# A change to a kernel

A Trainium2 kernel in Tile. Each change is traced through the code before it is run; then its result is given, and at the end why.

## The inputs

From the reference program:

~~~python
D_MODEL = 1024
BATCH = 1
SEQ = 2048
DEPTH = 1
DEC_BATCH = 8
DEC_SEQ = 16
PAST_LEN = 512
CHUNK = 64
HEAD_DIM = 64
N_FOX = 6
N_RWKV = 6
N_MEM = 4
W_FOX = N_FOX * HEAD_DIM
W_RWKV = N_RWKV * HEAD_DIM
W_MEM = N_MEM * HEAD_DIM
D_MIX = W_FOX + W_RWKV + W_MEM
N_MEM_TOK = 256
LORA_W = 32
LORA_A = 32
Q_BLOCK = 128
NORM_EPS = 1e-6
GN_EPS = 64e-5
FOX_COLS = 4 * W_FOX + N_FOX
RWKV_COLS = 4 * W_RWKV + LORA_W + LORA_A
MEM_COLS = 2 * W_MEM
N_IN = FOX_COLS + RWKV_COLS + MEM_COLS
kernel_name = "fox_rwkv7_memxattn_streaming_step"
_drawn_inputs = setup_inputs
def setup_inputs(seed: int = 0) -> dict:
    key = jax.random.key(seed)
    ks = iter(jax.random.split(key, 48))
    def nrm(shape, s=1.0):
        return s * jax.random.normal(next(ks), shape, jnp.float32)
    def gain(shape):
        return 1.0 + 0.05 * nrm(shape)
    return {
        "x_prompt": nrm((BATCH, SEQ, D_MODEL)),
        "x_sample": nrm((DEC_BATCH, DEC_SEQ, D_MODEL)),
        "mem_prompt": nrm((BATCH, N_MEM_TOK, D_MODEL)),
        "cache_fox_k": nrm((DEPTH, DEC_BATCH, PAST_LEN, N_FOX, HEAD_DIM)),
        "cache_fox_v": nrm((DEPTH, DEC_BATCH, PAST_LEN, N_FOX, HEAD_DIM)),
        "cache_fox_logf": jax.nn.log_sigmoid(2.0 + nrm((DEPTH, DEC_BATCH, PAST_LEN, N_FOX))),
        "cache_mem_k": nrm((DEPTH, DEC_BATCH, N_MEM_TOK, N_MEM, HEAD_DIM)),
        "cache_mem_v": nrm((DEPTH, DEC_BATCH, N_MEM_TOK, N_MEM, HEAD_DIM)),
        "state_rwkv": nrm((DEPTH, DEC_BATCH, N_RWKV, HEAD_DIM, HEAD_DIM), 0.3),
        "state_rwkv_shift": nrm((DEPTH, DEC_BATCH, 1, RWKV_COLS)),
        "norm_g": gain((DEPTH, D_MODEL)),
        "w_in": nrm((DEPTH, D_MODEL, N_IN), D_MODEL ** -0.5),
        "fox_q_g": gain((DEPTH, HEAD_DIM)),
        "fox_k_g": gain((DEPTH, HEAD_DIM)),
        "fox_b_f": 2.0 + 0.1 * nrm((DEPTH, N_FOX)),
        "rwkv_mu": jax.random.uniform(next(ks), (DEPTH, RWKV_COLS), jnp.float32, 0.1, 0.9),
        "rwkv_w0": -0.5 + 0.5 * nrm((DEPTH, W_RWKV)),
        "rwkv_w_up": nrm((DEPTH, LORA_W, W_RWKV), 0.3 * LORA_W ** -0.5),
        "rwkv_a0": 0.1 * nrm((DEPTH, W_RWKV)),
        "rwkv_a_up": nrm((DEPTH, LORA_A, W_RWKV), 0.5 * LORA_A ** -0.5),
        "rwkv_k_k": 0.85 + 0.05 * nrm((DEPTH, W_RWKV)),
        "rwkv_k_a": gain((DEPTH, W_RWKV)),
        "rwkv_r_k": 0.1 * nrm((DEPTH, W_RWKV)),
        "rwkv_gn_w": gain((DEPTH, W_RWKV)),
        "rwkv_gn_b": 0.01 * nrm((DEPTH, W_RWKV)),
        "mem_norm_g": gain((DEPTH, D_MODEL)),
        "w_mem_kv": nrm((DEPTH, D_MODEL, 2 * W_MEM), D_MODEL ** -0.5),
        "mem_q_g": gain((DEPTH, HEAD_DIM)),
        "mem_k_g": gain((DEPTH, HEAD_DIM)),
        "w_out": nrm((DEPTH, D_MIX, D_MODEL), D_MIX ** -0.5),
    }
def setup_inputs(seed=0):
    import zlib
    import numpy as np
    out = dict(_drawn_inputs(seed))
    spreads = {}
    factors = {'cache_fox_logf': 3.513,
     'fox_q_g': 21.475,
     'rwkv_k_k': 89.248,
     'rwkv_gn_w': 4.286,
     'rwkv_gn_b': 34.599,
     'mem_q_g': 21.369}
    for name, (base, spread) in spreads.items():
        noise = np.random.default_rng([zlib.crc32(name.encode()), seed]).standard_normal(out[name].shape)
        drawn = base * np.exp(spread * noise) if base else spread * noise
        out[name] = __import__('jax').numpy.asarray(drawn.astype(out[name].dtype))
    for name, factor in factors.items():
        out[name] = (out[name] * factor).astype(out[name].dtype)
    return out
~~~

## The kernel

This version passes the check below. Parts that the changes do not touch are left out, as marked.

~~~python
import collections
import math
from contextlib import ExitStack
import concourse.bass as bass
import concourse.tile as tile
from concourse import mybir
from concourse._compat import with_exitstack
F32 = mybir.dt.float32
F32R = mybir.dt.float32r
BF16 = mybir.dt.bfloat16
AF = mybir.ActivationFunctionType
ALU = mybir.AluOpType
AX = mybir.AxisListType
D = 1024
KC = 8
XKB = 8
# ... lines 17 to 23 left out
WRAW, WHL = 2, 4
# ... lines 25 to 29 left out
TP = 2048
NT = 2176
NTT = 17
FQ, FK, FV, FG = 0, 384, 768, 1158
RW = 1542
LORA = RW + 1152
RG = RW + 1216
MQ, MG = 3142, 3398
EPS = 1e-6
# ... lines 39 to 41 left out
V_G, V_MG, V_MU, V_W0, V_A0, V_KK, V_KA, V_RK, V_GNW, V_GNB = 0, 8, 16, 29, 32, 35, 38, 41, 44, 47
NV = 50
@with_exitstack
def kernel_body(ctx: ExitStack, tc: tile.TileContext, I: dict, O: dict):
    nc = tc.nc
    V, S, G, PE, SY = nc.vector, nc.scalar, nc.gpsimd, nc.tensor, nc.sync
    VG = G if VGP else V
    def mm(out, lhsT, rhs, start=True, stop=True):
        PE.matmul(out, lhsT, rhs, start=start, stop=stop, skip_group_check=True)
    def tt(e, out, a, b, op):
        e.tensor_tensor(out=out, in0=a, in1=b, op=op)
    def stt(out, a, s, b, op0, op1):
        V.scalar_tensor_tensor(out=out, in0=a, scalar=s, in1=b, op0=op0, op1=op1)
    def ts(e, out, a, s1, s2, op0, op1):
        e.tensor_scalar(out=out, in0=a, scalar1=s1, scalar2=s2, op0=op0, op1=op1)
# ... lines 57 to 60 left out
    M, A_, SUB, MAX = ALU.mult, ALU.add, ALU.subtract, ALU.max
    pools = _Pools(tc)
    dram = pools(ctx, "dram", space=bass.MemoryType.DRAM)
    def dt(name, shape, dtype=F32, bufs=1, tag=None):
        return dram.tile(shape, dtype, tag=tag or name, name=name, bufs=bufs)
# ... lines 66 to 69 left out
    fg_d = dt("fg_d", [384, NT])
    mg_d = dt("mg_d", [256, NT])
# ... lines 72 to 74 left out
    def ct(name, shape, dtype=F32):
        return cp.tile(shape, dtype, tag=name, name=name)
    ident = ct("ident", [128, 128])
    SY.dma_start(ident, I["ident"])
    vec = ct("vec", [128, NV])
    SY.dma_start(vec, I["vec"])
    gains = ct("gains", [128, 2, 64])
    bf_b = ct("bf_b", [128, 6])
# ... lines 83 to 86 left out
    fl = ct("fl", [128, NTT, 6])
    ncn_c = ct("ncn", [128, 6])
    nck = ct("nck", [128, 6, 16])
    off = ct("off", [128, 16, 6])
    one1 = ct("one1", [128, 1])
# ... lines 92 to 96 left out
    def rsqrt_small(out, ssum, n, scale, eps):
        ts(V, out, ssum, scale, eps, M, A_)
        tt(G, out, out, mhalf[:, :n], ALU.pow)
    with ExitStack() as p1:
        c1 = pools(p1, "c1")
        rv = pools(p1, "rv")
        sm = pools(p1, "sm", bufs=2)
        ce = pools(p1, "ce")
        rw = pools(p1, "rw")
        xs_ = pools(p1, "xs")
        ws = pools(p1, "ws", bufs=WHL)
        def c1t(name, shape, dtype=F32, pool=c1):
            return pool.tile(shape, dtype, tag=name, name=name)
# ... lines 110 to 118 left out
        for dst, src, s1, s2 in ((HW0, V_W0, 0.5, 0.0), (HA0, V_A0, 0.5, 0.0), (NKK, V_KK, -1.0, 0.0),
                                 (HKK, V_KK, 0.5, 0.0), (HKA, V_KA, 0.5, 0.0), (OHKA, V_KA, -0.5, 1.0),
                                 (GW5, V_GNW, 0.5, 0.0), (GB5, V_GNB, 0.5, 0.0)):
# ... lines 122 to 132 left out
        AR0 = [c1t(f"AR0_{j}", [128, 2, 512], F32, ce) for j in range(2)]
# ... lines 134 to 143 left out
        pj = pools(p1, "pj", bufs=3, space=bass.MemoryType.PSUM)
        pg = pools(p1, "pg", bufs=2, space=bass.MemoryType.PSUM)
        ps = pools(p1, "ps", space=bass.MemoryType.PSUM)
        split = {}
        def wd_load(*parts, src="w_in"):
            where, n = [], 0
            for c0, w in parts:
                if where and where[-1][0] + where[-1][1] == c0:
                    where[-1][1] += w
                else:
                    where.append([c0, w, n])
                n += w
            key = (src, *parts)
            kept = split.get(key)
            if kept is None and src == "w_in":
                split[key] = dt(f"w{len(split)}_d", [256, 8 * n])
            hl = [[], []]
            for j, k0 in enumerate(range(0, KC, 4)):
                both = ws.tile([128, 2, 4, 256], F32R, tag="hl", name="w")
                flat = both.rearrange("p a k c -> p (a k c)")[:, :8 * n]
                hi, lo = (flat[:, 4 * n * a:4 * n * (a + 1)].rearrange("p (k c) -> p k c", c=n) for a in range(2))
                if kept is not None:
                    SY.dma_start(flat.bitcast(F32), kept[128 * j:128 * j + 128])
                else:
                    raw = ws.tile([128, 4, 256], F32, tag="w", name="wraw", bufs=WRAW)[:, :, :n]
                    for c0, w, o in where:
                        SY.dma_start(raw[:, :, o:o + w], I[src][128 * k0:128 * (k0 + 4), c0:c0 + w].rearrange("(k p) c -> p k c", p=128))
                    S.copy(hi, raw)
                    tt(G, lo, raw, hi.bitcast(F32), SUB)
                    if key in split:
                        SY.dma_start(split[key][128 * j:128 * j + 128], flat.bitcast(F32))
                hl[0].append(hi)
                hl[1].append(lo)
            return hl
        def proj_d(hl, c, m, xk, off, n):
            out = pj.tile([128, 512], F32, tag="pj", name="pjd")
            for k in range(KC):
# ... lines 181 to 261 stand in the diff
                if it == 3:
                    S.copy(sho[:m, ci, 8:9], out[:m, npr - 1:npr])
                if off + n > 512:
                    sp = out[:m, npr:n].rearrange("p (s t) -> p s t", t=16)
                    S.copy(sho[:m, ci, 0:8], sp[:, :, 15])
                    xss = (rv if key in "gv" else rw).tile([128, 128], F32, tag="xssk" if key == "l" else "xss" + key, name="xss" + key, bufs=3)
                    x3 = xss[:m, :].rearrange("p (s t) -> p s t", t=16)
                    S.activation(x3[:, :, 1:16], sp[:, :, 0:15], AF.Identity, scale=mu)
                    G.tensor_copy(x3[:, :, 0], shp[:m, ci, :])
                    stt(x3, sp, om, x3, M, A_)
# ... lines 272 to 290 stand in the diff
                for j in range(2):
                    tmp = rw.tile([32, 512], F32, tag=("e1", "e3")[j], name="ltmp")[:, :n]
                    S.activation(tmp, src[32 * j:32 * j + 32, :n], AF.Identity if j else AF.Tanh)
                    hi = LW[0:32, j, off:off + n]
                    V.tensor_copy(hi, tmp)
                    V.tensor_copy(LW[64:96, j, off:off + n], hi.bitcast(F32))
                    tt(V, LW[32:64, j, off:off + n], tmp, hi.bitcast(F32), SUB)
        state = {"n": 0}
        quarters = [(0, 0), (1, 1), (0, 1), (1, 0)]
        def at(h, a=0):
            return slice(64 * (h ^ a), 64 * (h ^ a) + 64)
        def per_head(sq, nt):
            pss = ps.tile([128, 512], F32, tag="ra", name="pss")
            for t in range(nt):
                for j in range(2):
                    mm(pss[64 * j:64 * j + 64, t:t + nt + 1:nt], sq[:, 128 * t + 64 * j:128 * t + 64 * j + 64],
                       bones[:, 0:128:64].bitcast(F32))
            r = sm.tile([128, 8], F32, tag="inv", name="inv")[:, :2 * nt]
            V.tensor_copy(r, pss[:, :2 * nt])
            return r
        def spread(out, r, nt):
            n = 2 * nt
            pt = ps.tile([128, 512], F32, tag="ra", name="spt")
            PE.transpose(pt[0:n, 0:128], r, ident)
            rr = sm.tile([8, 128], F32, tag="spr", name="spr", bufs=1)[:n]
# ... lines 316 to 320 left out
        def rwkv_in(p, k, r, v, g, sample, tok0):
# ... lines 322 to 329 left out
            t_ = {}
            for nm in ("e1", "e2", "e3", "e5"):
                t_[nm] = rw.tile([128, 512], F32, tag=nm, name=nm)[:, :n]
# ... lines 333 to 338 left out
            zw = ps.tile([128, 512], F32, tag="ra", name="zw")
            mm(zw[:, :n], WUP[:, 0, 128 * p:128 * (p + 1)], LW[:, 0, lo_:lo_ + n])
            S.activation(e1, zw[:, :n], AF.Tanh, bias=col(HW0), scale=0.5)
            za = ps.tile([128, 512], F32, tag="ra", name="za")
# ... lines 343 to 362 left out
            bk = rv.tile([128, 8, 2, 64], F32, tag="bk", name="bk")
# ... lines 364 to 367 left out
            gm = rv.tile([128, 2, 8, 128], F32, tag="gm", name="gm", bufs=2)
# ... lines 369 to 377 left out
            pbn = ps.tile([128, 512], F32, tag="ra", name="pbn")
# ... lines 379 to 408 left out
        def rwkv_mid(p, sample, n, nch, tok0, ar, xtb, xd, gm, wc, gt, bv, bk, v):
# ... lines 410 to 453 left out
            bt = rv.tile([128, 2, 8, 64], F32, tag="bt", name="bt")
            two = rv.tile([128, 2, 1024], F32, tag="su", name="su")
# ... lines 456 to 465 left out
            turn = lambda to, src, h: mm(to, src, ident[at(h), at(h)])
# ... lines 467 to 494 left out
        def rwkv_scan(p, sample, n, nch, tok0, ar, xtb, gm, bt, wc, gt, bv, su):
            ch3 = lambda ap: ap.rearrange("p (c t) -> p c t", t=64)
            if sample:
# ... lines 498 to 501 left out
                for c in range(nch):
# ... lines 503 to 506 left out
                    pb = sm.tile([128, 64], F32, tag="pb", name="pb_")
# ... lines 508 to 562 left out
            for c in range(8):
                states.append(cur)
                mm(pS[:, c, :], AD[:, c, :], cur, start=False)
                dst = st[:, c, :]
# ... lines 567 to 571 left out
            G.tensor_copy(ST[:, p, :], cur)
            return p, sample, n, nch, tok0, gt, bv, py, None
        def rwkv_out(p, sample, n, nch, tok0, gt, bv, py, so):
            nt = n // 128
            two = rv.tile([128, 2, 512], F32, tag="bt", name="yd")
            ysb, sq = two[:, 0, :n], two[:, 1, :n]
# ... lines 578 to 580 left out
            S.activation(sq, yc, AF.Square)
            S.copy(ysb, yc)
            r = per_head(sq, nt)
            rsqrt_small(r, r, 2 * nt, 1.0 / 64, GN_EPS)
            spread(sq, r, nt)
            stt(ysb, ysb, vh[:, GW5 + p:GW5 + p + 1], sq, M, M)
            stt(bv, bv, vh[:, GB5 + p:GB5 + p + 1], ysb, A_, A_)
            tt(V, bv, bv, gt, M)
            SY.dma_start(o_d[384 + 128 * p:384 + 128 * (p + 1), tok0:tok0 + n], bv)
            if sample:
                for c in range(2):
                    pt = pg.tile([128, 512], F32, tag="gr", bufs=2, name="pst")
                    for s in range(4):
                        PE.transpose(pt[0:64, 128 * s:128 * s + 128], so[:, c, s, :], ident)
                    sst = rv.tile([64, 4, 2, 64], F32, tag="gm", name="sst", bufs=2)
# ... lines 596 to 608 stand in the diff
        def targets(what, t, nt):
            if what in "KV":
                return [rows(x, t, nt) for x in ((mk_d, O["mk_p"]) if what == "K" else (mv_d, O["mv_p"]))]
            r = [rows({"q": q_d, "k": k_d, "v": v_d, "m": mq_d}[what], t, nt)]
            if what in "kv":
                r.append(rows(O[f"f{what}_s"], 0, 1) if t == 16 else rows(O[f"f{what}_p"], t, nt))
            return r
        def normed(o_, whats):
            nt, nh = o_.shape[1], o_.shape[2]
            sq = sm.tile([128, 8, 64], F32, tag="nsq", name="nsq", bufs=1)[:, :nt * nh]
            s4 = sq.rearrange("p (t h) d -> p t h d", h=nh)
            S.activation(s4, o_, AF.Square)
            r_ = sm.tile([128, 8], F32, tag="nr", name="nr")[:, :nt * nh]
            V.tensor_reduce(out=r_, in_=sq, op=A_, axis=AX.X)
            rsqrt_small(r_, r_, nt * nh, 1.0 / 64, EPS)
            tt(V, s4, o_, bc(r_.rearrange("p (t h) -> p t h", h=nh), [128, nt, nh, 64]), M)
            if len(set(whats)) == 1:
                whats = whats[:1]
            n = nh // len(whats)
# ... lines 628 to 639 stand in the diff
            spans_ = [(0, 2, parts[0])] if len(parts) == 2 and parts[1] == (whats[0], parts[0][1] + 128) else [
                (j, 1, x) for j, x in enumerate(parts)]
            for j, m, (w, c) in spans_:
                for dst in targets(w, t0, nt):
                    SY.dma_start(dst[:, :, c:c + 128 * m], o_[:, :, 128 * j:128 * (j + m)])
# ... lines 645 to 652 stand in the diff
                for t in range(m):
# ... lines 654 to 674 stand in the diff
                th = sm.tile([128, 512], F32, tag="gth", name="gth")[:, :nb]
                S.activation(th, out[:, :nb], AF.Tanh, scale=0.5)
                stt(th, th, 1.0, out[:, :nb], A_, M)
# ... lines 678 to 695 stand in the diff
                raw = xs_.tile([128, 512], F32, tag="xraw", name="craw", bufs=3)[:, :src.shape[1]]
                SY.dma_start(raw, src)
                S.copy(dst, raw)
            stt(centre, bones.bitcast(F32), -1.0 / 64, ident, M, A_)
            SY.dma_start(seqm, I["seqm"])
            SY.dma_start(first16, I["first16"])
            for j, n in enumerate(("w_up", "a_up")):
                raw = xs_.tile([128, 512], F32, tag="xraw", name="uraw", bufs=3)[0:32, 0:384]
                SY.dma_start(raw, I[n])
                S.copy(WUP[0:32, j, :], raw)
                S.copy(WUP[32:64, j, :], WUP[0:32, j, :].bitcast(F32))
                tt(V, WUP[64:96, j, :], raw, WUP[0:32, j, :].bitcast(F32), SUB)
        def forget():
            tri = sm.tile([128, 2, 128], F32, tag="nsq", name="tri", bufs=1)
            SY.dma_start(tri, I["tri"])
            tl = sm.tile([128, 512], F32, tag="gth", name="forget")
            lf, *w = (tl[:, 102 * j:102 * j + 102] for j in range(4))
            flf = fl.rearrange("p t h -> p (t h)")
            ts(V, w[0], flf, -1.0, None, M, ALU.bypass)
            tt(V, w[0], w[0], flf, MAX)
            S.activation(w[0], w[0], AF.Exp, scale=-1.0)
            ts(V, w[1], w[0], 1.0, 2.0, M, A_)
# ... lines 718 to 720 left out
            ts(V, w[2], w[1], 1.0 / 17, None, M, ALU.bypass)
# ... lines 722 to 729 left out
            pc = ps.tile([128, 512], F32, tag="ra", name="pc")
# ... lines 731 to 741 left out
            pn = ps.tile([128, 512], F32, tag="ra", name="pn")
# ... lines 743 to 746 left out
            on = sm.tile([96, 128], F32, tag="nsq", name="on", bufs=1)
# ... lines 748 to 751 left out
        def memory_x():
            tiles = [rw.tile([128, 2, 256], F32R, tag=t_, name="xm") for t_ in ("e1", "e2", "e3", "e5", "xsk", "xsr")]
            tiles.append(rv.tile([128, 2, 256], F32R, tag="xsg", name="xm", bufs=2))
            tiles.append(rv.tile([128, 2, 256], F32R, tag="bv", name="xm", bufs=2))
            memx.extend(prep_x(0, 256, I["mem"], I["memT"], V_MG, tiles))
        def last_columns():
            V.memset(sho[64:128, 12, :], 0.0)
            for c0 in range(0, 13, 4):
                cn = min(4, 13 - c0)
                pt = ps.tile([128, 512], F32, tag="ra", name="psh")
                for c in range(cn):
                    PE.transpose(pt[0:9, 128 * c:128 * c + 128], sho[:, c0 + c, :], ident)
                shr = sm.tile([128, 512], F32, tag="gth", name="shr")[0:9]
                S.copy(shr[:, :128 * cn], pt[0:9, :128 * cn])
                for a, m, to in (((0, 512, 512 * (c0 // 4)),), ((0, 512, 512),), ((0, 128, 1024), (128, 384, 1216)),
                                 ((0, 64, 1152),))[c0 // 4]:
                    for src, rr in ((O["rh_s"], slice(0, 8)), (O["rh_p"], slice(8, 9))):
                        SY.dma_start(src[:, to:to + m], shr[rr, a:a + m])
        waiting, scanned, scols = [], [], []
        def finish():
            if waiting:
                scanned.append(rwkv_scan(*rwkv_mid(*waiting.pop())))
        def output():
            while scanned:
                rwkv_out(*scanned.pop())
        for it in range(4):
            samp = it == 0
# ... lines 779 to 803 stand in the diff
                if (it, p) in SAMP:
                    output()
                    finish()
                    q = SAMP.index((it, p))
                    waiting.append(rwkv_in(q, *scols[q], True, TP))
                if (it, p) == (3, 2):
                    last_columns()
                mine = others[CUT[it][p]:CUT[it][p + 1]]
                for j, f in enumerate(mine):
                    if j == min(OUT, len(mine) - 1):
                        output()
                    if it == 3 and p == 2:
                        if j == FIN:
                            finish()
                        if j == MX:
                            memory_x()
                        if j >= len(mine) - 2:
# ... lines 821 to 827 stand in the diff
        for p in range(3):
            PE.transpose(pt[0:64, 128 * p:128 * p + 128], ST[:, p, :], ident)
        sst = rv.tile([64, 6, 64], F32, tag="gm", name="sstp", bufs=2)
        S.copy(sst, pt[0:64, 0:384].rearrange("p (h k) -> p h k", k=64))
        SY.dma_start(O["rs_p"].rearrange("h v k -> v h k"), sst)
    with ExitStack() as p2:
        lt = pools(p2, "lt", bufs=2)
        c2 = pools(p2, "c2")
        def c2t(name, shape, dtype=F32):
            return c2.tile(shape, dtype, tag=name, name=name)
        wk = pools(p2, "wk", bufs=2)
# ... lines 839 to 847 left out
        SY.dma_start(negm, I["negm"])
        NB = c2t("NB", [128, 4, 6, 16])
        for qb in range(4):
            tt(V, NB[:, qb], nck, bc(off[:, 4 * qb, :], [128, 6, 16]), A_)
# ... lines 852 to 872 left out
        def split_keys(k1, k2, src, n):
            src = src[:, :n]
# ... lines 875 to 878 left out
        def turned_in(src, n):
            t_ = c2.tile([128, 4, 128], F32, tag="tok", name="tok", bufs=3)[:, :n // 128]
            SY.dma_start(t_, src.rearrange("(t p) c -> p t c", p=128))
            pt = qa.tile([128, 512], F32, tag="pt", bufs=PTB, name="pt")
# ... lines 883 to 885 left out
        def values_in(vt, vsrc, nt):
            t_ = c2.tile([128, 4, 2, 64], F32, tag="tok", name="vtok", bufs=3)[:, :nt]
# ... lines 888 to 911 left out
        def mem_keys(U, hp):
            cs = slice(128 * hp, 128 * hp + 128)
            def step():
# ... lines 915 to 924 left out
        def queries(U, q, qsrc, qb, hp, fox):
# ... lines 926 to 928 left out
            def load():
# ... lines 930 to 937 left out
                for h in range(2):
                    src = pt[64 * h:64 * h + 64]
# ... lines 940 to 947 left out
                      qa.tile([128, 512], F32, tag="pt", bufs=PTB, name="pm"))
# ... lines 949 to 974 left out
                pr = qa.tile([128, 512], F32, tag="pt", bufs=PTB, name="pr")
# ... lines 976 to 988 left out
        def attend(U, q, qb, hp, fox, gsrc, dst):
# ... lines 990 to 1034 left out
            def step(i):
# ... lines 1036 to 1039 left out
            def ending():
                rb, gt = (lt.tile([128, 512], F32, tag=t_, name=t_, bufs=1) for t_ in ("rb2", "gt"))
# ... lines 1042 to 1046 left out
            def sums():
# ... lines 1048 to 1053 left out
                R["rb"] = lt.tile([128, 512], F32, tag="rb2", name="rb2", bufs=1)
# ... lines 1055 to 1063 left out
        def sample(fox, hp):
# ... lines 1065 to 1083 left out
                pt = qa.tile([128, 512], F32, tag="pt", bufs=PTB, name="pt3")
# ... lines 1085 to 1088 left out
            def masked(h):
                rr = slice(64 * h, 64 * h + 64)
                D = R["D", h] = big("sD")
# ... lines 1092 to 1128 left out
            def turn(h):
                PT = R["PT", h] = R["D", h][:, 1280:1920].rearrange("p (a b) -> p a b", b=128)
                for g0 in range(0, nall // 128, 4):
                    gn = min(4, nall // 128 - g0)
                    pt = qa.tile([128, 512], F32, tag="pt", bufs=PTB, name="pt3b")
                    for t in range(gn):
                        PE.transpose(pt[:, 128 * t:128 * t + 128], R["sb"][:, 128 * (g0 + t):128 * (g0 + t) + 128], ident)
                    S.copy(PT[:, g0:g0 + gn, :], pt[:, :128 * gn].rearrange("p (a b) -> p a b", b=128))
            def values():
                po = qa.tile([128, 512], F32, tag="pt", bufs=PTB, name="po3")
# ... lines 1139 to 1162 left out
        def out_weights(ks):
            W = {}
# ... lines 1165 to 1188 left out
                py = qa.tile([128, 512], F32, tag="pt", bufs=PTB, name="py")
# ... lines 1190 to 1212 left out
                ohs["held"] = hl = lt.tile([128, 2, 5, 128], F32R, tag="oh", name="oh")[:, :, 0:4]
# ... lines 1214 to 1219 left out
                py = qa.tile([128, 512], F32, tag="pt", bufs=PTB, name="py")
# ... lines 1221 to 1232 left out
        for hp in range(2):
            U = {}
# ... lines 1235 to 1242 left out
        W0, first = out_weights((3, 4, 5))
# ... lines 1244 to 1254 left out
        for hp in range(3):
            U = {}
# ... lines 1257 to 1262 left out
        at, mix = 0, []
# ... lines 1264 to 1268 left out
        for j, (_, main, nend) in enumerate(units):
# ... lines 1270 to 1282 left out
        held, last = project_last(W, U)
# ... lines 1284 to 1286 left out
        mix.sort(key=lambda x: x[:3])
# ... lines 1288 to 1293 left out
_TICK = 10240 / 3
# ... lines 1295 to 1305 left out
    def __call__(self, ctx, name, bufs=1, space=None):
# ... lines 1307 to 1314 left out
    for _, k in dims[1:]:
        n *= k
    return n
def _columns(off, dims, memo={}):
    key = (off, tuple(map(tuple, dims)))
    if key not in memo:
        at = [off]
# ... lines 1322 to 1388 left out
        wide = sum(k > 1 and "SB" in space(a) for k, a in zip(sizes, ins))
# ... lines 1390 to 1417 left out
    history, deps, tiles, tile = {}, [], [], {}
# ... lines 1419 to 1439 left out
    ins, eng, cost, deps, tiles, tile = prog
# ... lines 1441 to 1482 left out
        self.shape, self.free, self.base, self.last, self.turned, self.cells = None, {}, 0, -1e9, -1e9, {}
# ... lines 1484 to 1496 left out
        s, _ = self.starts(c, ready)
# ... lines 1498 to 1507 left out
        t0, t1 = s / _TICK, (s + max(own, 1)) / _TICK
# ... lines 1509 to 1513 left out
        self.ins, self.eng, self.cost, deps, tiles, self.tile = prog
# ... lines 1515 to 1518 left out
        self.before = before = [sorted({node[j] for k in m for j in deps[k]} - {x}) for x, m in enumerate(nodes)]
# ... lines 1520 to 1522 left out
        self.queue, self.uses, self.left, first = {}, {}, {}, {}
# ... lines 1524 to 1535 left out
        self.after = [sorted({q for n in used[x] for q in over.get(pool[n], ())}) for x in range(count)]
        self.spent = [self.length([self.cost[k] for k in m], e) for m, e in zip(nodes, of)]
        self.below, gate = [0] * count, {}
# ... lines 1539 to 1558 left out
        at, rank = 0, []
# ... lines 1560 to 1562 left out
        first = min(x for x in range(self.count) for n in self.used[x] if self.pool[n].startswith("c2"))
# ... lines 1564 to 1566 left out
def _schedule(p, rank, stay, loose=()):
# ... lines 1568 to 1572 left out
    array, held = _Array(), {"DVE": [], "Pool": []}
# ... lines 1574 to 1594 left out
    while len(order) < count:
# ... lines 1596 to 1598 left out
        for e, xs in cand.items():
# ... lines 1600 to 1617 left out
        _, _, x, e, s, r = best
# ... lines 1619 to 1642 left out
        else:
            wait = 0
            if e == "DVE" and c.shares:
                wait = max([b - s for a, b, z in held["Pool"][-4:] if a < s < b and (c.two or z.reads)], default=0)
            elif e == "Pool":
                wait = max([b - s for a, b, z in held["DVE"][-4:] if a < s < b and (z.two or c.reads)], default=0)
            free[e], end[x] = s + wait + c.own, s + wait + c.time
            if e == "Pool" or c.shares and e == "DVE":
                held[e].append((s + wait, free[e], c))
# ... lines 1652 to 1671 left out
        for j, at in why[x]:
# ... lines 1673 to 1681 left out
        for _ in range(_AGAIN):
# ... lines 1683 to 1685 left out
    _, start = min(found, key=lambda x: x[0])
    at = {}
# ... lines 1688 to 1690 left out
    out, part = [], []
# ... lines 1692 to 1737 left out
    cols = [a["norm_g"][0].reshape(8, 128).T, a["mem_norm_g"][0].reshape(8, 128).T,
            shift_cols(a["rwkv_mu"])[:, :, 0]]
# ... lines 1740 to 1748 left out
    it, tt = np.meshgrid(i % 64, i % 64, indexing="ij")
# ... lines 1750 to 1766 left out
def _build(arrays):
# ... lines 1768 to 1770 left out
    ins = {n[3:]: nc.dram_tensor(n, v.shape, _mybir.dt.from_np(v.dtype), kind="ExternalInput").ap()
# ... lines 1772 to 1782 left out
~~~

## The check

Each version is built for the chip and then run in the instruction-level simulator with its race detector on. The run must end, and the outputs must be finite and agree with the reference within bounds. A version can fail by a data race, a semaphore race, a deadlock, NaN or inf, wrong values, a read of memory that it has not written, or a refusal by the build. The simulator fills memory that was never written with NaN and refuses most reads of bytes that still belong to an earlier tile. Tile gives a tile its slot at its first write; tiles of one tag take their slots in the order in which the code first writes them, while other ready work may be reordered; a deadlock over slots is found when the kernel is built. The race detector takes semaphore waits and drains, with what follows from them, as order. Queue order serves between TensorE's matmuls and transposes, except in the row-tile case below; on another engine it does not order a compute instruction's write after an earlier compute instruction's read, whatever the distance. It also counts as data races, when nothing orders them, two engines on one PSUM bank and 32-partition quadrant, reads included; two matmuls from different row tiles of one tiling mode into one bank and quadrant; and two Pool instructions in which different Q7 cores both read or both write the same 16 partitions, the cores being counted from each operand's start partition. A wait on an engine's compute instruction covers its earlier compute instructions. Most reads of SBUF or PSUM bytes last written under another tensor's name are refused, padding included.

## Change 1, to the kernel above

~~~diff
--- before.py
+++ after.py
@@ -181,81 +181,92 @@
                 for a, b in ((0, 0), (0, 1), (1, 0)):
                     mm(out[:m, :n], hl[a][k // 4][:, k % 4, c:c + m], xk[k][:, b, off:off + n],
                        start=(k == 0 and a + b == 0), stop=(k == KC - 1 and a == 1))
+            if "rb" in held and off < 256:
+                tt(V, out[:m, :n], out[:m, :n], held["rb"][:m, off:off + n], M)
             return out
         def spans(tok0, off, n):
             a = min(max(512 - off, 0), n)
             return [(o, m, t) for o, m, t in ((0, a, tok0 + off), (a, n - a, TP)) if m]
+        held = {}
+        def prep_first(xT, between):
+            rsq = held["rsq"] = c1t("rsq0", [128, 5])
+            rb = held["rb"] = xs_.tile([128, 512], F32, tag="rb", name="rb")
+            wide_ = [rv.tile([128, 3, 640], F32, tag="gm", name="xraw", bufs=2) for _ in range(2)]
+            wide_ += [rv.tile([128, 1, 640], F32, tag=t_, name="xraw") for t_ in ("bk", "bt")]
+            raws = [wide_[k // 3][:, k % 3] if k < 6 else wide_[k - 4][:, 0] for k in range(KC)]
+            toks = rv.tile([128, 2, 1024], F32, tag="su", name="xtok")
+            toks = [toks[:, 0], toks[:, 1]] + [x.rearrange("p a t -> p (a t)") for x in AR0]
+            ssq = sm.tile([128, 8], F32, tag="rsq", name="ssq")
+            xk = [xs_.tile([128, 2, 640], F32R, tag="xk", name="xk", bufs=XKB) for _ in range(KC)]
+            for t0, t1 in ((0, 2), (2, 5)):
+                c0, c1 = 128 * t0, 128 * t1
+                for j, k in enumerate((0, 3, 6, 7)):
+                    for a, w, r0 in spans(0, c0, c1 - c0):
+                        SY.dma_start(wide_[j][:, :, c0 + a:c0 + a + w],
+                                     xT[128 * k:128 * (k + wide_[j].shape[1]), r0:r0 + w].rearrange("(k p) t -> p k t", p=128))
+                if not t0:
+                    for k in range(KC):
+                        g, hl = vec[:, V_G + k:V_G + k + 1], xk[k]
+                        if k % 2:
+                            ts(V, hl[:, 0, :c1], raws[k][:, :c1], g, None, M, ALU.bypass)
+                        else:
+                            S.activation(hl[:, 0, :c1], raws[k][:, :c1], AF.Identity, scale=g)
+                        stt(hl[:, 1, :c1], raws[k][:, :c1], g, hl[:, 0, :c1].bitcast(F32), M, SUB)
+                    between()
+                for t in range(t0, t1):
+                    r0 = TP if t == 4 else 128 * t
+                    xt = toks[t % 4]
+                    SY.dma_start(xt, I["x"][r0:r0 + 128, :])
+                    S.activation(xt, xt, AF.Square, accum_out=ssq[:, t:t + 1])
+                rsqrt_small(rsq[:, t0:t1], ssq[:, t0:t1], t1 - t0, 1.0 / D, EPS)
+                pb = ps.tile([128, 512], F32, tag="ra", name="pb")
+                for t in range(t0, t1):
+                    mm(pb[:, 128 * t - c0:128 * t - c0 + 128], rsq[:, t:t + 1].to_broadcast([128, 128]), ident)
+                rb4 = sm.tile([128, 512], F32, tag="nsq", name="rb4", bufs=1) if t0 else rb
+                S.copy(rb4[:, 0:c1 - c0], pb[:, 0:c1 - c0])
+                if t0:
+                    for k in range(KC):
+                        raw, hl = raws[k], xk[k]
+                        stt(raw[:, c0:c1], raw[:, c0:c1], vec[:, V_G + k:V_G + k + 1], rb4[:, 0:c1 - c0], M, M)
+                        S.copy(hl[:, 0, c0:c1], raw[:, c0:c1])
+                        tt(G if k % 2 else V, hl[:, 1, c0:c1], raw[:, c0:c1], hl[:, 0, c0:c1].bitcast(F32), SUB)
+            return xk
         def prep_x(tok0, n, xtok, xT, gcol, tiles=None, between=lambda: None):
             nt = n // 128
-            first = n == 640
             ssq = sm.tile([128, 2, 8], F32, tag="ssq", name="ssq")
             rsq = sm.tile([128, 8], F32, tag="rsq", name="rsq")
             rb = xs_.tile([128, 512], F32, tag="rb", name="rb")
-            rb4 = sm.tile([128, 512], F32, tag="nsq", name="rb4", bufs=1) if first else None
-            xk, raws = [], []
-            for t0, t1 in ((0, 2), (2, 5)) if first else ((0, nt),):
-                c0, c1 = 128 * t0, 128 * t1
-                if first:
-                    m = c1 - c0
-                    sqs = [rv.tile([128, 8, 256], F32, tag="gm", name="xsq", bufs=2)] if not t0 else [
-                        rv.tile([128, 5, 384], F32, tag="gm", name="xsq", bufs=2), rv.tile([128, 3, 384], F32, tag="su", name="xsq2")]
-                    pq = ps.tile([128, 512], F32, tag="ra", name="pq")
-                    if not t0:
-                        threes = [ws.tile([128, 2, 4, 256], F32, tag="hl", name="xraw").rearrange("p x a b -> p (x a b)")[
-                            :, 0:1920].rearrange("p (k c) -> p k c", k=3) for _ in range(2)]
-                        threes += [rv.tile([128, 1, 640], F32, tag=t_, name="xraw") for t_ in ("bk", "bt")]
-                        raws = [threes[k // 3][:, k % 3] if k < 6 else threes[k - 4][:, 0] for k in range(KC)]
-                    for j, k in enumerate((0, 3, 6, 7)):
-                        for a, w, r0 in spans(tok0, c0, m):
-                            SY.dma_start(threes[j][:, :, c0 + a:c0 + a + w],
-                                         xT[128 * k:128 * (k + threes[j].shape[1]), r0:r0 + w].rearrange("(k p) t -> p k t", p=128))
-                    for k in range(KC):
-                        sq = sqs[k // 5 if t0 else 0][:, k % 5 if t0 else k, :]
-                        S.activation(sq, raws[k][:, c0:c1], AF.Square)
-                        if k:
-                            tt(V, sqs[0][:, 0, :], sqs[0][:, 0, :], sq, A_)
-                    for t in range(t1 - t0):
-                        mm(pq[:, t:t + 1], sqs[0][:, 0, 128 * t:128 * t + 128], one1, start=t == 0)
-                    rsqrt_small(rsq[:, t0:t1], pq[:, 0:t1 - t0], t1 - t0, 1.0 / D, EPS)
-                else:
-                    for t in range(t0, t1):
-                        r0 = tok0 + 128 * t
-                        for j in range(2):
-                            xt = xs_.tile([128, 512], F32, tag="xraw", name="xt", bufs=3)
-                            SY.dma_start(xt, xtok[r0:r0 + 128, 512 * j:512 * j + 512])
-                            S.activation(xt, xt, AF.Square, accum_out=ssq[:, j, t:t + 1])
-                    tt(V, ssq[:, 0, :nt], ssq[:, 0, :nt], ssq[:, 1, :nt], A_)
-                    rsqrt_small(rsq[:, t0:t1], ssq[:, 0, t0:t1], t1 - t0, 1.0 / D, EPS)
-                pb = (ps if first else pj).tile([128, 512], F32, tag="ra" if first else "pj", name="pb")
-                for t in range(t0, t1):
-                    mm(pb[:, 128 * t - c0:128 * t - c0 + 128], rsq[:, t:t + 1].to_broadcast([128, 128]), ident)
-                cuts = [(rb, 0, c0, min(c1, 512))] + ([(rb4, 512, 512, 640)] if c1 > 512 else [])
-                for r_, o, a, b in cuts:
-                    S.copy(r_[:, a - o:b - o], pb[:, a - c0:b - c0])
-                for k in range(KC):
-                    if not t0:
-                        xk.append(tiles[k] if tiles else xs_.tile([128, 2, 640], F32R, tag="xk", name="xk", bufs=XKB))
-                        if not first:
-                            raws.append(xs_.tile([128, 512], F32, tag="xraw", name="xraw", bufs=3))
-                            SY.dma_start(raws[k][:, :n], xT[128 * k:128 * (k + 1), tok0:tok0 + n])
-                    raw, hl = raws[k], xk[k]
-                    for r_, o, a, b in cuts:
-                        stt(raw[:, a:b], raw[:, a:b], vec[:, gcol + k:gcol + k + 1], r_[:, a - o:b - o], M, M)
-                    S.copy(hl[:, 0, c0:c1], raw[:, c0:c1])
-                    tt(G if k % 2 else V, hl[:, 1, c0:c1], raw[:, c0:c1], hl[:, 0, c0:c1].bitcast(F32), SUB)
-                if not t0:
-                    between()
+            for t in range(nt):
+                r0 = tok0 + 128 * t
+                for j in range(2):
+                    xt = xs_.tile([128, 512], F32, tag="xraw", name="xt", bufs=3)
+                    SY.dma_start(xt, xtok[r0:r0 + 128, 512 * j:512 * j + 512])
+                    S.activation(xt, xt, AF.Square, accum_out=ssq[:, j, t:t + 1])
+            tt(V, ssq[:, 0, :nt], ssq[:, 0, :nt], ssq[:, 1, :nt], A_)
+            rsqrt_small(rsq[:, :nt], ssq[:, 0, :nt], nt, 1.0 / D, EPS)
+            pb = pj.tile([128, 512], F32, tag="pj", name="pb")
+            for t in range(nt):
+                mm(pb[:, 128 * t:128 * t + 128], rsq[:, t:t + 1].to_broadcast([128, 128]), ident)
+            S.copy(rb[:, :n], pb[:, :n])
+            xk = []
+            for k in range(KC):
+                hl = tiles[k] if tiles else xs_.tile([128, 2, 640], F32R, tag="xk", name="xk", bufs=XKB)
+                raw = xs_.tile([128, 512], F32, tag="xraw", name="xraw", bufs=3)[:, :n]
+                SY.dma_start(raw, xT[128 * k:128 * (k + 1), tok0:tok0 + n])
+                stt(raw, raw, vec[:, gcol + k:gcol + k + 1], rb[:, :n], M, M)
+                S.copy(hl[:, 0, :n], raw)
+                tt(G if k % 2 else V, hl[:, 1, :n], raw, hl[:, 0, :n].bitcast(F32), SUB)
+                xk.append(hl)
+            between()
             return xk
-        def shifted(hl, c, m, ci, xk, blocks, it, key, extra=0, tok0=0):
+        def shifted(source, m, ci, blocks, it, key):
             xs = (rv if key in "gv" else rw).tile([128, 513], F32, tag="xsk" if key == "l" else "xs" + key, name="xs" + key,
                                                    bufs=2 if key in "gv" else 1)
             G.tensor_copy(xs[:m, 0:1], carry[:m, ci:ci + 1])
             mu, om = vec[:m, V_MU + ci:V_MU + ci + 1], omu[:m, ci:ci + 1]
             xss = None
             for off, n in blocks:
-                out = proj_d(hl, c, m + extra, xk, off, n)
-                if extra:
-                    forget_cols(out[64:70, :n], spans(tok0, off, n))
+                out = source(off, n)
                 npr = min(512 - off, n)
                 S.activation(xs[:m, off + 1:off + npr + 1], out[:m, :npr], AF.Identity, scale=mu)
                 stt(xs[:m, off:off + npr], out[:m, :npr], om, xs[:m, off:off + npr], M, A_)
@@ -272,19 +283,13 @@
             if it < 3:
                 G.tensor_copy(carry[:m, ci:ci + 1], xs[:m, 512:513])
             return xs[:m, 0:512], xss
-        def forget_cols(src, where):
-            n = sum(x[1] for x in where)
-            sb = sm.tile([128, 512], F32, tag="gth", name="fsb")[64:70, :n]
-            S.copy(sb, src)
-            pt = pj.tile([128, 512], F32, tag="pj", name="pf")
-            for t in range(n // 128):
-                PE.transpose(pt[:, 6 * t:6 * t + 6], sb[:, 128 * t:128 * t + 128], ident[64:70, 64:70])
-            for a, m, r0 in where:
-                t0, t1, nt = a // 128, r0 // 128, m // 128
-                tt(V, fl[:, t1:t1 + nt, :], pt[:, 6 * t0:6 * (t0 + nt)].rearrange("p (t h) -> p t h", h=6),
-                   bf_b.unsqueeze(1).to_broadcast([128, nt, 6]), A_)
-        def lora_in(hl, xk, blocks, it, tok0):
-            xs, xss = shifted(hl, 0, 64, 12, xk, blocks, it, "l", 6, tok0)
+        def lora_in(sb, blocks, it):
+            def turned_(off, n):
+                pt = pj.tile([128, 512], F32, tag="pj", name="plo")
+                for t in range(n // 128):
+                    PE.transpose(pt[0:64, 128 * t:128 * t + 128], sb[:, off // 128 + t, :], ident)
+                return pt
+            xs, xss = shifted(turned_, 64, 12, blocks, it, "l")
             for src, off, n in ((xs, 0, 512), (xss, 512, 128)):
                 if src is None:
                     continue
@@ -596,13 +601,6 @@
                     S.copy(sst, pt[0:64, :].rearrange("p (s h k) -> p s h k", h=2, k=64))
                     for h in range(2):
                         SY.dma_start(O["rs_s"][4 * c:4 * c + 4, 2 * p + h].rearrange("s v k -> v s k"), sst[:, :, h, :])
-        turned = []
-        def after(*step):
-            if turned:
-                f, *args = turned.pop()
-                f(*args)
-            if step:
-                turned.append(step)
         GAIN = {"q": qg8[:, 0, :], "m": qg8[:, 1, :], "k": gains[:, 0, :], "K": gains[:, 1, :], "v": None, "V": None}
         def rows(ap, t0, nt):
             return ap[128 * t0:128 * (t0 + nt)].rearrange("(t p) c -> p t c", p=128)
@@ -628,12 +626,17 @@
             for j, w in enumerate(whats):
                 tt(G, o_[:, :, n * j:n * j + n], s4[:, :, n * j:n * j + n],
                    GAIN[w].unsqueeze(1).unsqueeze(1).to_broadcast([128, nt, n, 64]), M)
+        def scaled(dst, src, t0):
+            if "rsq" not in held or t0 > 1:
+                return S.copy(dst, src)
+            for t in range(src.shape[1]):
+                S.activation(dst[:, t], src[:, t], AF.Identity, scale=held["rsq"][:, t0 + t:t0 + t + 1])
         def put(out, parts, t0):
             nt, n = out.shape[1], len(parts)
             o_ = sm.tile([128, 512], F32, tag="qk", name="qk")[:, :128 * nt * n].rearrange("p (t c) -> p t c", t=nt)
             h4 = lambda ap: ap.rearrange("p t (h d) -> p t h d", d=64)
             whats = [w for w, _ in parts]
-            S.copy(o_, out)
+            scaled(o_, out, t0)
             n = sum(GAIN[w] is not None for w in whats)
             if n:
                 normed(h4(o_[:, :, :128 * n]), whats[:n])
@@ -645,8 +648,7 @@
         def columns(parts):
             base = {"q": FQ, "k": FK, "v": FV, "m": MQ, "K": 0, "V": 256}
             return [(base[w] + c, 128) for w, c in parts]
-        def wide(parts, xk, nt, t0):
-            hl = wd_load(*columns(parts), src="w_mem" if parts[0][0] in "KV" else "w_in")
+        def token_major(hl, xk, nt, n):
             for a in range(0, nt, 2):
                 m = min(2, nt - a)
                 out = pj.tile([128, 2, 256], F32, tag="pj", name="pjt")
@@ -654,21 +656,25 @@
                     ts_ = slice(128 * (a + t), 128 * (a + t) + 128)
                     for k in range(KC):
                         for x, y in ((0, 0), (0, 1), (1, 0)):
-                            mm(out[:, t], xk[k][:, x, ts_], hl[y][k // 4][:, k % 4],
+                            mm(out[:, t, :n], xk[k][:, x, ts_], hl[y][k // 4][:, k % 4],
                                start=k == 0 and x + y == 0, stop=k == KC - 1 and x == 1)
-                put(out[:, :m], parts, 16 if a == 4 else t0 + a)
-        def narrow(hl, c, part, xk, blocks, tok0):
-            for off, nb in blocks:
-                out = proj_d(hl, c, 128, xk, off, nb)
-                sb = sm.tile([128, 512], F32, tag="gth", name="tsb")[:, :nb]
-                S.copy(sb, out[:, :nb])
-                after(turn, sb, off, nb, part, tok0)
-        def turn(sb, off, nb, part, tok0):
-            pt = pj.tile([128, 512], F32, tag="pj", name="ptok")
-            for t in range(nb // 128):
-                PE.transpose(pt[:, 128 * t:128 * t + 128], sb[:, 128 * t:128 * t + 128], ident)
-            for a, m, r0 in spans(tok0, off, nb):
-                put(pt[:, a:a + m].rearrange("p (t c) -> p t c", c=128), [part], r0 // 128)
+                yield a, m, out[:, :m]
+        def wide(parts, xk, nt, t0):
+            hl = wd_load(*columns(parts), src="w_mem" if parts[0][0] in "KV" else "w_in")
+            for a, m, out in token_major(hl, xk, nt, 256):
+                put(out, parts, 16 if a == 4 else t0 + a)
+        def first_wide(hl, xk, nt, t0):
+            sb = sm.tile([128, 512], F32, tag="gth", name="lsb")[:, :64 * nt].rearrange("p (t c) -> p t c", c=64)
+            for a, m, out in token_major(hl, xk, nt, 198):
+                t = 16 if a == 4 else t0 + a
+                scaled(sb[:, a:a + m], out[:, :, 128:192], t)
+                if "rsq" in held and t < 2:
+                    for j in range(m):
+                        stt(fl[:, t + j, :], out[:, j, 192:198], held["rsq"][:, a + j:a + j + 1], bf_b, M, A_)
+                else:
+                    tt(V, fl[:, t:t + m, :], out[:, :, 192:198], bf_b.unsqueeze(1).to_broadcast([128, m, 6]), A_)
+                put(out[:, :, 0:128], [("m", 128)], t)
+            return sb
         def gate(hl, c, dst, xk, blocks, tok0):
             for off, nb in blocks:
                 out = proj_d(hl, c, 128, xk, off, nb)
@@ -678,18 +684,16 @@
                 for a, m, r0 in spans(tok0, off, nb):
                     SY.dma_start(dst[:, r0:r0 + m], th[:, a:a + m])
         def pair(xk, blocks, tok0, *two):
-            at = lambda w, c: {"f": FG, "g": MG, "m": MQ}[w] + c
+            at = lambda w, c: {"f": FG, "g": MG}[w] + c
             hl = wd_load(*((at(w, c), 128) for w, c in two))
             for j, (w, c) in enumerate(two):
-                if w == "m":
-                    narrow(hl, 128 * j, (w, c), xk, blocks, tok0)
-                else:
-                    gate(hl, 128 * j, (fg_d if w == "f" else mg_d)[c:c + 128], xk, blocks, tok0)
-        def constants():
+                gate(hl, 128 * j, (fg_d if w == "f" else mg_d)[c:c + 128], xk, blocks, tok0)
+        def norm_gains():
             for dst, a, b in ((qg8, "fox_q_g", "mem_q_g"), (gains, "fox_k_g", "mem_k_g")):
                 SY.dma_start(dst[:, 0, :], I[a].partition_broadcast(128))
                 SY.dma_start(dst[:, 1, :], I[b].partition_broadcast(128))
             ts(V, qg8, qg8, 0.125, None, M, ALU.bypass)
+        def constants():
             mg, mG = (x.rearrange("p a b -> p (a b)") for x in (maskG, I["maskG"]))
             for dst, src in ((bones, I["bones"]), (mg, mG), (reset[:, 0:512], I["reset"][:, 0:512]),
                              (reset[:, 512:640], I["reset"][:, 512:640])):
@@ -779,25 +783,31 @@
             tok0, n = 512 * it, 640 if samp else 512
             blocks = [(0, 256), (256, 384)] if samp else [(0, 512)]
             lora = []
-            xk = prep_x(tok0, n, I["x"], I["xT"], V_G, between=lambda: lora.append(wd_load((LORA, 64), (FV + 384, 6))))
-            lora_in(*lora, xk, blocks, it, tok0)
+            between = lambda: lora.append(wd_load((MQ + 128, 128), (LORA, 64), (FV + 384, 6)))
+            held.clear()
+            xk = prep_first(I["xT"], between) if samp else prep_x(tok0, n, I["x"], I["xT"], V_G, between=between)
+            nt, t0 = n // 128, 4 * it
+            if not it:
+                norm_gains()
+            lsb = first_wide(*lora, xk, nt, t0)
             if not it:
                 constants()
+            lora_in(lsb, blocks, it)
             if it == 3:
                 forget()
-            nt, t0 = n // 128, 4 * it
             others = [lambda p=p: wide(p, xk, nt, t0) for p in (
                 (("q", 0), ("q", 128)), (("q", 256), ("m", 0)), (("k", 0), ("k", 128)), (("v", 0), ("v", 128)),
                 (("k", 256), ("v", 256)))]
             others += [lambda p=p: pair(xk, blocks, tok0, *p) for p in (
-                (("m", 128), ("f", 0)), (("f", 128), ("f", 256)), (("g", 0), ("g", 128)))]
+                (("f", 0), ("f", 128)), (("f", 256), ("g", 0)), (("g", 128),))]
             for p in range(3):
                 finish()
                 cols = {}
                 for two in ((("k", RW + 384, 3), ("r", RW, 0)), (("v", RW + 768, 6), ("g", RG, 9))):
                     hl = wd_load(*((c0 + 128 * p, 128) for _, c0, _ in two))
                     for j, (key, _, ci) in enumerate(two):
-                        cols[key] = shifted(hl, 128 * j, 128, ci + p, xk, blocks, it, key)
+                        cols[key] = shifted(lambda off, n, hl=hl, j=j: proj_d(hl, 128 * j, 128, xk, off, n), 128, ci + p,
+                                            blocks, it, key)
                 waiting.append(rwkv_in(p, *(cols[x][0] for x in "krvg"), False, tok0))
                 if samp:
                     scols.append([cols[x][1] for x in "krvg"])
@@ -821,7 +831,6 @@
                             w = "KV"[j - len(mine) + 2]
                             wide(((w, 0), (w, 128)), memx, 2, 0)
                     f()
-        after()
         finish()
         output()
         pt = ps.tile([128, 512], F32, tag="ra", name="pst")
~~~

### Trace

1. The hunks in order.
- `proj_d` gains an in-place PSUM multiply by `held["rb"]` when `off < 256`.
- `prep_first` is new. It uses a c1 tile `rsq0`, tags `rb`, `gm` x2, `bk`, `bt`, `su`, `rsq`, `xk`, `ra`, `nsq`, and both `AR0` tiles.
- `prep_x` loses its 640-token branch.
- `shifted` takes a `source` callable. `forget_cols` goes, and `lora_in` now transposes from a token-major SBUF tile.
- `after`/`turned`/`narrow`/`turn` go. `scaled`, `token_major` and `first_wide` arrive.
- `pair` handles gates only, and `norm_gains` splits from `constants`.
- The main loop is reordered, with a 198-column first weight load.

2. Are all raw bytes in `prep_first` written before they are read? `wide_` has shapes 3, 3, 1, 1 for k = 0, 3, 6, 7. For t0=0, `spans(0, 0, 256)` gives (0,256,0). For t0=2, `spans(0, 256, 384)` gives a = 256, so (0,256,256) and (256,128,2048): columns 256..511 and 512..639. `raws[5]` is `wide_[1][:, 2]`, `raws[6]` is `wide_[2][:, 0]`, and `raws[7]` is `wide_[3][:, 0]`. The first pass reads only `:c1` = 256 columns and the second only 256:640. Every read range is covered.

3. Do the new shapes enlarge any tag? A `gm` slot holds 2*8*128 = 2048 floats, against 1920 used. `bk` is 1024 against 640 and `bt` is 1024 against 640. `su` is 2048 against 2048, and `nsq` is 512 against 512. The only visible growth in SBUF is `rsq0`, 20 bytes plus padding, so no total is formed.

4. Slots. Both `gm` slots, `bk`, `bt` and `su` are last used inside `prep_first`, and none of their readers waits on a later tile. `between()` takes two of four `hl` and two `w` slots, and `hl` no longer carries raw data. `rb4` on `nsq` (one buffer) is read in the second k loop, before `normed` first writes its `nsq` tile. No cycle forms.

5. Token statistics. The token squares go to `toks[t % 4]`: t=0 and t=1 use `su`, t=2 and t=3 use `AR0`, and t=4 uses `toks[0]` again. `xt` is [128,1024], matching `I["x"][r0:r0 + 128, :]`. For t=4, r0 = 2048. The reload at t=4 is a DMA after an ACT read and write, and Tile tracks that as a dependency on the tile. `accum_out=ssq[:, t:t + 1]` fills columns 0..1 before the first `rsqrt_small` and 2..4 before the second.

6. Does writing x squared into `AR0` destroy something persistent? `AR0` is a pair of single tiles in `ce`. If a left-out line clears part of it once and later code relies on those zeros, the values would be wrong. Lines 134 to 143, 322 to 329, 333 to 338 and 343 to 362 are left out, so the printed text neither shows nor excludes such a clear. It stays as the open risk.

7. Broadcast scale. For t0=0, `pb` columns 0..255 are copied to `rb[:, 0:256]`, and `rb[:, 256:512]` is never written. Can `proj_d` read that part? In it 0 the blocks are (0,256) and (256,384). The condition `off < 256` admits only off=0 with n=256, which reads 0:256. The second block is skipped, and its tokens were scaled in `raw` by `rb4[:, 0:384]`. For it ≥ 1, `held.clear()` removes the key before block (0,512). That closes it.

8. Operands of the multiply: one PSUM input and one SBUF input on VectorE with fp32 output to PSUM, which the Trainium skill's PSUM page permits. PE write, V rewrite and S read on one bank are serialised by Tile's bank tracking.

9. Unscaled xk for tokens 0..255. hi = g*raw rounded into F32R, either by `ts` on V (odd k) or by Identity with `scale=g` on S (even k). lo = raw*g - hi by `stt`. This is the earlier split without the per-token factor. That factor is linear through the projection and can be applied afterwards.

10. Is each output scaled exactly once? `wide` goes through `put`, then `scaled(o_, out, t0)`. For a=0, t0=0, rows t=0,1 use rsq columns 0 and 1. At a=2, t0=2 gives a plain copy, and at a=4, t0=16 gives a plain copy. Feature-major outputs use `rb` in `proj_d`. LoRA columns are scaled into `sb` and then transposed, bypassing `proj_d`. Forget columns take `stt(... rsq[:, a + j:a + j + 1], bf_b, M, A_)`, where t < 2 implies a=0. The memory call with t0=0 happens in it 3, where "rsq" is absent. No double or missing scale exists.

11. Weight load `(MQ + 128, 128), (LORA, 64), (FV + 384, 6)`. The starts are 3270, 2694 and 1152, so nothing merges, and the offsets are 0, 128 and 192 with n=198. 8n = 1584 fits in 2048. The DRAM copy is [256, 1584] and is reused in it 1..3 under the same key. `first_wide` reads 0:128 as m, 128:192 as LoRA and 192:198 as forget, in agreement.

12. `token_major` with n=198 writes `out[:, t, :198]`. Its readers touch 0:198 only, so the unwritten 198:256 is never read. Row t=1's `start` clears the bank's written bits, but row t=0's group is already complete in PE order, so no partial sum is lost. `wide` passes 256 and reads 256.

13. `put(..., [("m", 128)], t)`: one part gives `o_` as [128,m,128], two heads and gain `qg8[:, 1]`. The destination is `mq_d` columns 128:256, rows t..t+m, or row block 16 at a=4. `norm_gains()` runs before the first `first_wide`, so `qg8` and `gains` have writers.

14. `lora_in`: `sb` is [128, nt, 64]. Block (256,384) transposes indices 2, 3, 4 into `pt[0:64, 0:384]`. In `shifted`, npr = 256 and the sample part is columns 256:384, i.e. token tile 16. For it 3 the block gives indices 0..3 and `sho` takes column 511. `gth` has two buffers, with no other `gth` tile between `lsb` and its last read: `constants` uses `xraw`, and `forget` comes after `lora_in`. It holds.

15. Forget values: by it 3, `fl` tiles 0..15 and 16 are all written (t=0,2 and 16 in it 0, then four per pass) before `forget()`.

16. Pair list: f 0, f 128, f 256, g 0, g 128 covers 384 and 256 gate rows. `others` still has eight entries, so `CUT` indices stand. The single-part load has n=128 and `c=0`, in bounds. Query m 0 stays in `wide` and m 128 is in `first_wide`.

17. Closures: `lambda off, n, hl=hl, j=j` binds the current weights. `held` is rebound by `held, last = project_last(W, U)` only in the second phase, after every reader of the dictionary has been traced. Removing `after()` leaves no pending step, since `narrow` was its only printed caller.

18. Weighing: every printed access closes. The riskiest new access is the `rb` read in `proj_d`, closed by `off < 256` together with `held.clear()`. The remaining doubt is the reuse of `AR0` as scratch, whose initial contents stand in unseen lines; a fault there would appear as wrong values. The forecast is a pass.

Verdict before the run: it passes the check (chance of passing: 75 in 100).

### Result

The version passed the check. It also gave the right result on a Trainium2 chip.

## Why change 1 passed

A near version read memory that it had not written, or went out of bounds:

~~~text
RuntimeError: Attempt to read data for sbuf tensor qg8_77 (id: 11) accessed memory that's uninitialized
~~~

From that version to this one:

~~~diff
--- before.py
+++ after.py
@@ -689,9 +689,10 @@
             for j, (w, c) in enumerate(two):
                 gate(hl, 128 * j, (fg_d if w == "f" else mg_d)[c:c + 128], xk, blocks, tok0)
-        def constants():
+        def norm_gains():
             for dst, a, b in ((qg8, "fox_q_g", "mem_q_g"), (gains, "fox_k_g", "mem_k_g")):
                 SY.dma_start(dst[:, 0, :], I[a].partition_broadcast(128))
                 SY.dma_start(dst[:, 1, :], I[b].partition_broadcast(128))
             ts(V, qg8, qg8, 0.125, None, M, ALU.bypass)
+        def constants():
             mg, mG = (x.rearrange("p a b -> p (a b)") for x in (maskG, I["maskG"]))
             for dst, src in ((bones, I["bones"]), (mg, mG), (reset[:, 0:512], I["reset"][:, 0:512]),
@@ -787,4 +788,6 @@
             xk = prep_first(I["xT"], between) if samp else prep_x(tok0, n, I["x"], I["xT"], V_G, between=between)
             nt, t0 = n // 128, 4 * it
+            if not it:
+                norm_gains()
             lsb = first_wide(*lora, xk, nt, t0)
             if not it:
~~~

The easiest place to break is the move of the first normalisation. In the passing kernel before the change, `constants()` filled `qg8` after `lora_in`. The first `put` came later, through `wide` in `others`, and that order protected the gains.

The change makes `first_wide` call `put(out[:, :, 0:128], [("m", 128)], t)` before `constants()`. `put` reaches `normed`, whose `tt(G, ...)` reads `GAIN["m"]`, which is `qg8[:, 1, :]`. The near version still loaded `qg8` inside `constants()`, so the first such read met unwritten bytes. The message names `qg8_77` as uninitialized.

This version has `if not it: norm_gains()` ahead of `first_wide`. Both DMA writes into `qg8` and the 0.125 scaling therefore precede the read in program order, and Tile turns that order into waits. The deciding rule is the checker's refusal to read memory never written, as the message shows; Tile can order a read only after writes traced before it.

The other new risk, the deferred norm factor, holds as well. `off < 256` limits `proj_d` to the written part of `rb`, `t0 > 1` limits `scaled` to the first two token tiles, and `held.clear()` ends both after the first pass.

The trace in hindsight. Step 13 decided it: it found that `norm_gains()` precedes the first `first_wide`, exactly the point on which the near version failed. Steps 7 and 10 closed the scaling risks.

Step 6 rested on left-out lines, asking whether squares written into `AR0` destroy contents needed later. The passing simulator run and the right result on the chip settle that doubt for this kernel and these inputs. The trace named no fault.

To carry over. When a change calls a helper earlier than before, follow every constant the helper reads, including those reached through a table such as `GAIN`, and check that its load is traced before the new first call.
